# A change to a kernel

A Trainium2 kernel in raw Bass. Each change is traced through the code before it is run; then its result is given, and at the end why.

## The inputs

From the reference program:

~~~python
D_MODEL = 1024
BATCH = 1
SEQ = 256
DEPTH = 2
POOL_WIDTH = D_MODEL // 4
POOL_WINDOWS = (2, 4, 8, 16)
POOL_GROUPS = len(POOL_WINDOWS)
POOL_GROUP_DIM = POOL_WIDTH // POOL_GROUPS
CONV_WIDTH = D_MODEL // 4
CONV_K = 3
HEAD_DIM = 64
ATTN_HEADS = 8
ATTN_WIDTH = ATTN_HEADS * HEAD_DIM
ROPE_DIM = HEAD_DIM // 4
ROPE_THETA = 500000.0
MOBA_BLOCK = 256
MOBA_TOPK = 3
Q_CHUNK = 32
N_BRANCH = 3
IN_WIDTH = POOL_WIDTH + 3 * CONV_WIDTH + 3 * ATTN_WIDTH + N_BRANCH * D_MODEL
D_FF = -(-8 * D_MODEL // (3 * 256)) * 256
EPS = 1e-6
NEG = -1e30
POS_OFFSET_MAX = 1024
CHUNK = 64
Q_BLOCK = 128
MLA_HEADS = 8
DIFF_HEADS = 4
FOX_HEADS = 4
D_MIX = (MLA_HEADS + DIFF_HEADS + FOX_HEADS) * HEAD_DIM
MLA_Q_RANK = 384
MLA_KV_RANK = 256
MLA_NOPE = 64
MLA_ROPE = 32
MLA_V = HEAD_DIM
DIFF_QK = HEAD_DIM // 2
DIFF_V = HEAD_DIM
DIFF_ROT = DIFF_QK // 4
DIFF_W = DIFF_HEADS * HEAD_DIM
FOX_W = FOX_HEADS * HEAD_DIM
N_EXPERTS = 16
N_GROUPS = 4
GROUP_SIZE = N_EXPERTS // N_GROUPS
def setup_inputs(seed=0):
    out = dict(first_inputs(seed))
    for name, value in second_inputs(seed + 1).items():
        if name != "x":
            out[name + "_2"] = value
    return out
def setup_inputs(seed=0):
    import zlib
    import numpy as np
    out = dict(_drawn_inputs(seed))
    spreads = {}
    factors = {'q_norm_w': 4.896,
     'k_norm_w': 3.933,
     'mla_q_norm_g_2': 8.0,
     'mla_kv_norm_g_2': 6.269,
     'diff_lam_q1_2': 3.51,
     'diff_lam_k1_2': 6.007,
     'diff_subln_g_2': 2.831}
    for name, (base, spread) in spreads.items():
        noise = np.random.default_rng([zlib.crc32(name.encode()), seed]).standard_normal(out[name].shape)
        drawn = base * np.exp(spread * noise) if base else spread * noise
        out[name] = jnp.asarray(drawn.astype(out[name].dtype))
    for name, factor in factors.items():
        out[name] = (out[name] * factor).astype(out[name].dtype)
    return out
~~~

## The kernel

This version passes the check below. Parts that the changes do not touch are left out, as marked.

~~~python
from contextlib import ExitStack
import numpy as np
import concourse.bass as bass
from concourse import mybir
F32 = mybir.dt.float32
F32R = mybir.dt.float32r
I32 = mybir.dt.int32
ALU = mybir.AluOpType
ACT = mybir.ActivationFunctionType
AX = mybir.AxisListType
P = 128
T = 256
D = 1024
KD = D // P
NT = T // P
LAYERS = 2
COLS = 512
UNITS = 4 * COLS
RAW = 3
SPLIT = 3
EPS = 1e-6
HEADS = 8
HD = 64
ROT = 16
# ... lines 25 to 53 left out
G_LAYER = len(RING1)
# ... lines 55 to 73 left out
MH, MQ, MN = 8, 96, 64
DH, DW, DROT = 4, 32, 8
FH, FW = 4, 66
NE, FE = 16, 512
ALPHA = (2 * LAYERS) ** 0.25
CAP = 64
# ... lines 80 to 84 left out
S2_OUT = S2_UKV + 2
S2_MOE = S2_OUT + 4
# ... lines 87 to 96 stand in the diff
J2_MOE = J2_OUT + 2
# ... lines 98 to 102 left out
AJ = MH + 2 * DH + FH
JOBS = [MH + i for i in range(2 * DH)] + list(range(MH)) + [MH + 2 * DH + i for i in range(FH)]
FIRST_DIFF, FIRST_MLA, FIRST_FOX = 0, 2 * DH, 2 * DH + MH
# ... lines 106 to 116 left out
    def __init__(self, sem, per, prime=0, per2=0):
        self.sem, self.per, self.prime, self.per2 = sem, per, prime, per2
    def at(self, l, k):
        return self.sem, l * self.per + (k + self.prime)
    def at2(self, l, k):
        return self.sem, l * self.per2 + (k + self.prime + LAYERS * self.per)
# ... lines 123 to 144 left out
def constants():
    ident = np.eye(P, dtype=np.float32)
# ... lines 147 to 162 left out
    return {"c_fold": fold, "c_ident": ident, "c_mask": mask, "c_mask2": mask2, "c_tri": tri, "c_count": count.reshape(P, 2 * T),
            "c_slot": rows(np.tile(np.arange(1, CAP + 1), 2).astype(np.float32)), "c_freq": rows(freq), "c_order": rows(order), "c_lam": rows(lam)}
def program(nc, A, out):
    with ExitStack() as top:
        def sb(name, shape, dt=F32, ctx=top):
            return ctx.enter_context(nc.sbuf_tensor(name, shape, dt))
        def sem(name):
            return top.enter_context(nc.semaphore(name))
        def counted(name, per, prime=0, per2=0):
            return Count(sem(name), per, prime, per2)
        gp = top.enter_context(nc.psum_tensor("gp", [P, 2, NT, COLS], F32))
        mp = top.enter_context(nc.psum_tensor("mp", [P, 4, COLS], F32))
# ... lines 175 to 183 left out
        xt_lo = sb("xt_lo", [P, KD, T], F32R, ctx=turned)
        turned.close()
# ... lines 186 to 193 stand in the diff
        NF = (ROT + KR + DROT) // 2
# ... lines 195 to 244 left out
        two = ExitStack()
# ... lines 246 to 251 left out
        h_lo = sb("h_lo", [P, NT, D], F32R, ctx=two)
# ... lines 253 to 257 left out
        subg = sb("subg", [P, LAYERS, HD], ctx=two)
# ... lines 259 to 265 stand in the diff
        lamt = sb("lamt", [P, 2, DW], ctx=two)
# ... lines 267 to 271 left out
        pr = sb("pr", [P, NT, IN2], ctx=two)
# ... lines 273 to 275 left out
# ... lines 276 to 282 stand in the diff
# ... lines 283 to 293 left out
        dg = sb("dg", [P, NT, NE], ctx=two)
        slots = sb("slots", [P, 2 * CAP], ctx=two)
        key = sb("key", [P, NT, NE], ctx=two)
# ... lines 297 to 306 left out
        sc2 = sb("sc2", [P, 3, 3 * P], ctx=heads)
        pt2 = sb("pt2", [P, 3 * P], ctx=heads)
# ... lines 309 to 332 stand in the diff
# ... lines 333 to 358 left out
# ... lines 359 to 371 stand in the diff
# ... lines 372 to 395 left out
# ... lines 396 to 408 stand in the diff
# ... lines 409 to 417 left out
        y_taken = counted("y_taken", 0, 0, 4)
        chosen = counted("chosen", 0, 0, 1)
        chosen_sum = counted("chosen_sum", 0, 0, 1)
# ... lines 421 to 439 stand in the diff
        v_chain = sem("v_chain")
# ... lines 441 to 478 left out
        def expert_weights(l, e, i):
            if i < 4:
                rows = A["exp_w_gate_2" if i % 2 == 0 else "exp_w_up_2"][l, e, 4 * P * (i // 2):4 * P * (i // 2 + 1), :]
# ... lines 482 to 487 left out
# ... lines 488 to 499 stand in the diff
            return S2_MOE + (EXP_UNITS - 6 + i if e == NE - 1 else 6 * e + 4 + i)
# ... lines 501 to 522 left out
        MOD_BANK = (0, 1, 0, 0, 0, 2)
        MOD_COL = (0, 0, 0, 0, KD, 0)
        bank_gu, bank_y, bank_tr, bank_xg = gp[:, 0, 0, :], gp[:, 0, 1, :], gp[:, 1, 0, :], gp[:, 1, 1, :]
# ... lines 526 to 533 stand in the diff
        def chunks_of_tile(bank):
            return bank.rearrange("p (k t) -> p k t", k=4)
# ... lines 536 to 539 left out
        def _(sp):
            sp.dma_start(ident[:, :], A["c_ident"]).then_inc(ident_in, 16)
            sp.dma_start(crows[:, :], A["c"][0].rearrange("(a p) -> a p", p=P)).then_inc(c_in, 16)
# ... lines 543 to 562 left out
            for l in range(LAYERS):
                for g, item in enumerate(RING1):
# ... lines 565 to 569 left out
                    if item[0] == "ada" and item[1] >= 6 * ADA:
                        sp.sem_inc(column_0, 1)
                        if l < LAYERS - 1:
                            load_group(item, l, g)
                        else:
                            sp.sem_inc(landed[g % RAW].sem, 16)
                    else:
                        load_group(item, l, g)
            for l in range(LAYERS):
# ... lines 579 to 587 stand in the diff
                for s in range(S2_MOE):
# ... lines 589 to 659 left out
        def _(act):
# ... lines 661 to 820 left out
            for l in range(LAYERS):
                def split(s, l=l):
                    _, units, cols = weights2(s, l)
                    part, there, _, before = ring2(s)
# ... lines 825 to 834 left out
                def take(q, dst):
                    act.wait_ge(*w_used.at2(l, job2_end(q) + 1))
                    act.activation(dst, gp[:, q % 2, 0, 0:dst.shape[-1]], ACT.Copy).then_inc(pair_free[q % 2].sem, 1)
# ... lines 838 to 841 left out
                def attend(i):
                    if turned_here(i):
                        act.wait_ge(*t2_done.at2(l, turn_of(i) + 1))
                        w = turn_width(i)
# ... lines 846 to 861 stand in the diff
# ... lines 862 to 919 left out
                for b in (1, 3):
                    act.wait_ge(*tr_done.at2(l, X2_H + b + 1))
                    act.activation(xf[:, 2 * b:2 * b + 2, :], chunks(mp[:, b, :]), ACT.Copy).then_inc(xf_act.sem, 1)
# ... lines 923 to 925 left out
                def last_use(e, i):
                    _, _, read, before = ring2(unit_at(e, i))
# ... lines 928 to 948 stand in the diff
# ... lines 949 to 951 left out
                def every_expert():
                    with act.Fori(0, NE) as e:
                        act.wait_ge(*gu_done.at2(l, e + 1))
# ... lines 955 to 961 stand in the diff
# ... lines 962 to 964 left out
                with act.Else():
# ... lines 966 to 972 stand in the diff
                    split(1, l + 1)
        @block.vector
        def _(dve):
            chain = [0]
            def link(ins, base=0):
                chain[0] += 1
# ... lines 979 to 985 stand in the diff
                dve.wait_ge(*landed[g % RAW].at(l, 16 * (g // RAW + 1)))
# ... lines 987 to 1434 left out
            for l in range(LAYERS):
# ... lines 1436 to 1458 left out
                def attend(i):
# ... lines 1460 to 1477 stand in the diff
                                dst = oa[:, t, HD * job:HD * (job + 1)]
                            elif job < MH + 2 * DH:
# ... lines 1480 to 1483 left out
# ... lines 1484 to 1490 stand in the diff
# ... lines 1491 to 1495 left out
                    dve.tensor_reduce(lame[:, :], lamt[:, :, :], AX.X, ALU.add).then_inc(lam_sum.sem, 1)
# ... lines 1497 to 1537 left out
# ... lines 1538 to 1544 stand in the diff
                    if stage == 2:
                        lk(dve.tensor_reduce(rt[:, 0:pairs].rearrange("p (t h) -> p t h", t=NT), od[:, :, :].rearrange("p t (h d) -> p t h d", d=HD), AX.X, ALU.add))
                        dve.tensor_scalar(rv[:, 0:pairs], rt[:, 0:pairs], 1.0 / HD, EPS, ALU.mult, ALU.add).then_inc(rv2_ready.sem, 1)
                    if stage == 3:
                        reciprocal_root(pairs, rs2_ready.at2(l, 2), lk)
                        lk(dve.tensor_tensor(d1h, d1h, rr[:, 0:pairs].rearrange("p (t h) -> p t h", t=NT).unsqueeze(3).broadcast_to((P, NT, DH, HD)), ALU.mult))
                        dve.tensor_tensor(d1h, d1h, subc[:, :].unsqueeze(1).unsqueeze(1).broadcast_to((P, NT, DH, HD)), ALU.mult).then_inc(oa_ready.sem, 1)
# ... lines 1552 to 1683 left out
                lk(dve.tensor_scalar(many[:, :], many[:, :], float(CAP), None, ALU.is_gt))
                dve.tensor_copy(dense_i[:, :], many[:, :]).then_inc(flag_ready.sem, 1)
# ... lines 1686 to 1724 stand in the diff
                        for j in range(2):
                            ins = dve.scalar_tensor_tensor(out=by_pairs(cen[:, t, :], j), in0=in_pairs(x[:, t, :], j), scalar=ALPHA,
                                                           in1=by_pairs(y, j), op0=ALU.mult, op1=ALU.add)
                            ins.then_inc(y_taken.sem, 1)
                    dve.wait_ge(*y_taken.at2(l, 4))
# ... lines 1730 to 1734 left out
                def every_expert():
# ... lines 1736 to 1744 left out
                    with dve.Fori(0, NE) as e:
# ... lines 1746 to 1754 left out
                        for n in range(2):
                            ys = cen[:, :, COLS * n:COLS * (n + 1)]
# ... lines 1757 to 1763 stand in the diff
# ... lines 1764 to 1773 left out
        def _(pe):
# ... lines 1775 to 1977 left out
            for l in range(LAYERS):
# ... lines 1979 to 2031 left out
                def scores(j):
                    w = job_width(JOBS[j])
# ... lines 2034 to 2058 stand in the diff
                    if turned_here(i):
# ... lines 2060 to 2064 left out
                for s in range(S2_UQ):
# ... lines 2066 to 2073 left out
                    if s == 8:
                        pe.wait_ge(*mla_ready.at2(l, 1))
                        for b in range(3):
                            turn(mp[:, b, :], pr, 2 * P * b, 2 if b < 2 else 1).then_inc(tr_done.sem, 1)
# ... lines 2078 to 2081 left out
                    attend(s - S2_UQ + 1)
# ... lines 2083 to 2089 stand in the diff
                attend(AJ + 2)
                pe.wait_ge(*ft_lo.at2(l, X2_O + 2))
                product(S2_OUT)
# ... lines 2093 to 2099 stand in the diff
                product(S2_OUT + 2, (0,)).then_inc(tile_done.sem, 1)
                product(S2_OUT + 3, (0,)).then_inc(tile_done.sem, 1)
# ... lines 2102 to 2129 left out
                for t in range(NT):
                    mm = pe.matmul(small[:, 2 * NE:3 * NE], ones[:, :], picked[:, t, :], start=t == 0, stop=t == 1)
                mm.then_inc(chosen_sum.sem, 1)
# ... lines 2133 to 2143 stand in the diff
                        part, there, read, before = ring2(unit_at(e, i + n))
                        pe.wait_ge(*there.at2(l, 16 * (before + 1)))
                        units.append((parts_of(part, 4, COLS), read))
                    for c in range(4):
                        for n, (w, read) in enumerate(units):
                            columns = slice(CAP * order[n], CAP * (order[n] + 1))
                            mm = pe.matmul(bank[columns, :], a[:, chunk0 + c, column0:column0 + CAP], w[:, c, :],
                                           start=first and c == 0, stop=last and c == 3)
# ... lines 2152 to 2158 stand in the diff
                        part, there, read, before = ring2(unit_at(e, i))
                        pe.wait_ge(*there.at2(l, 16 * (before + 1)))
                        w = parts_of(part, 2, D)
                        for c in range(2):
                            chunk = 2 * (i - 4) + c
                            for n in range(2):
                                mm = pe.matmul(bank_y[CAP * n:CAP * (n + 1), :], ag[:, CAP * chunk:CAP * (chunk + 1)], w[:, c, COLS * n:COLS * (n + 1)],
                                               start=chunk == 0, stop=chunk == 3)
# ... lines 2167 to 2207 stand in the diff
                        pe.wait_ge(*ax_ready.at2(l, e))
                        gate_up(e, 0)
# ... lines 2210 to 2215 stand in the diff
                        down(e - 1)
# ... lines 2217 to 2219 left out
                    scatter(NE - 1).then_inc(y_done.sem, 1)
                    for c in (gu_done, ab2_turned, down_done):
                        pe.sem_inc(c.sem, NE)
                def every_expert():
                    for e in range(NE):
                        pe.wait_ge(*y_added.at2(l, e + 1))
                        for i in range(6):
# ... lines 2227 to 2233 left out
                            part, there, read, before = ring2(unit_at(e, i))
# ... lines 2235 to 2248 left out
                            if i in (3, 5):
                                done = (gu_done, down_done)[i // 5]
                                mm.then_inc(done.sem, 1)
                                pe.wait_ge(*done.at2(l, e + 1))
# ... lines 2253 to 2259 stand in the diff
                dense = pe.value_load(dense_i[0:1, 0:1], min_val=0, max_val=1)
# ... lines 2261 to 2269 left out
def kernel(**inputs):
# ... lines 2271 to 2278 left out
    for name, a in arrays.items():
        A[name.removeprefix("in_")] = nc.dram_tensor(name, a.shape, mybir.dt.from_np(a.dtype), kind="ExternalInput").ap()
# ... lines 2281 to 2283 left out
~~~

## The check

Each version is built for the chip and then run in the instruction-level simulator with its race detector on. The run must end, and the outputs must be finite and agree with the reference within bounds. A version can fail by a data race, a semaphore race, a deadlock, NaN or inf, wrong values, a read of memory that it has not written, or a refusal by the build. The simulator fills memory that was never written with NaN and refuses most reads of bytes that still belong to an earlier tile.

## Change 1, to the kernel above

~~~diff
--- before.py
+++ after.py
@@ -87,10 +87,13 @@
 S2_LAYER = S2_MOE
 assert S2_MOE % SPLIT == 0 and SPLIT == RAW
 EXP_UNITS = 6 * NE
-DEEP = 4 * RAW
-TURNS = EXP_UNITS // DEEP
-assert EXP_UNITS % DEEP == 0
-GROUP = 8
+LATE = 2
+SLOTS = LATE + 4 * RAW
+def slot_uses(m):
+    return len(range(m, EXP_UNITS, SLOTS))
+GROUP = 4
+GROUPS = NE // GROUP
+PAIRS = KD // 2
 J2_UQ = IN2_JOBS
 J2_UKV = J2_UQ + 2
 J2_OUT = J2_UKV + 2
@@ -186,8 +189,12 @@
         xfs = ExitStack()
         xf = sb("xf", [P, KD, T], ctx=xfs)
         xfs.close()
-        xg_first = sb("xg_first", [P, KD, GROUP * CAP])
-        ft = sb("ft", [P, 2, 2 * T])
+        xg = sb("xg", [P, 2, KD, GROUP * CAP])
+        fts = ExitStack()
+        ft = sb("ft", [P, 2, 2 * T], ctx=fts)
+        fts.close()
+        yx_hi = sb("yx_hi", [P, COLS], F32R)
+        yx_lo = sb("yx_lo", [P, COLS], F32R)
         ident = sb("ident", [P, P])
         ones = sb("ones", [P, P])
         mask = sb("mask", [P, 3 * P])
@@ -259,7 +266,10 @@
         fbias = sb("fbias", [P, LAYERS, FH], ctx=two)
         rw = sb("rw", [P, KD, 32], ctx=two)
         fold = sb("fold", [P, NE], ctx=two)
-        lparts = sb("lparts", [P, T], ctx=two)
+        routed = ExitStack()
+        lparts = sb("lparts", [P, T], ctx=routed)
+        routed.close()
+        back = sb("back", [P, T], F32R, ctx=two)
         rbias = sb("rbias", [P, NE], ctx=two)
         cgc = sb("cgc", [P, CQ + CKV], ctx=two)
         subc = sb("subc", [P, HD], ctx=two)
@@ -276,7 +286,7 @@
         rt1 = sb("rt1", [P, NT * MH * KR], ctx=latent)
         rt2 = sb("rt2", [P, NT * MH * KR], ctx=latent)
         latent.close()
-        xg_second = sb("xg_second", [P, KD, GROUP * CAP], ctx=two)
+        raw_late = sb("raw_late", [P, LATE, UNITS], ctx=two)
         nmax2 = sb("nmax2", [P, 3, NT], ctx=two)
         rsum2 = sb("rsum2", [P, 3, NT], ctx=two)
         rinv2 = sb("rinv2", [P, 3, NT], ctx=two)
@@ -309,24 +319,25 @@
         heads.close()
         raw_more = sb("raw_more", [P, RAW, UNITS], ctx=two)
         h_hi = sb("h_hi", [P, NT, D], F32R, ctx=two)
-        pick = sb("pick", [P, NT, GROUP * CAP], F32R, ctx=two)
+        pick = sb("pick", [P, 2, NT, GROUP * CAP], F32R, ctx=two)
         two.close()
         sg2, ab2 = pr[:, :, 0:COLS], pr[:, :, COLS:2 * COLS]
-        ag, yx = pr[:, 0, COLS:COLS + 4 * CAP], pr[:, 0, D:D + COLS]
+        ag = pr[:, 0, COLS:COLS + 4 * CAP]
         gx, ax = pr[0:CAP, 1, 0:COLS], pr[0:CAP, 1, COLS:D]
-        place = pr[:, :, D + COLS:D + COLS + 2 * CAP]
-        xg = (xg_first, xg_second)
-        back = cgc[:, 0:T]
+        gate_rows = pr[:, 0, D:D + 2 * GROUP * CAP].rearrange("p (b n) -> p b n", b=2)
+        gated = pr[:, 1, D:D + NT * GROUP * CAP].rearrange("p (t n) -> p t n", t=NT)
         oa = cen
         merged = u[:, :, 3 * COLS:5 * COLS]
         o = u[:, :, 0:COLS]
         stationary = {"xt": (xt_hi, xt_lo), "bt": (bt_hi, bt_lo), "at": (at_hi, at_lo)}
-        landed = [counted(f"landed{i}", 16 * G_LAYER // RAW, 0, 16 * (S2_MOE // RAW + TURNS)) for i in range(RAW)]
-        raw_read = [counted(f"raw_read{i}", G_LAYER // RAW, 1, S2_MOE // RAW + TURNS) for i in range(RAW)]
-        landed_more = [counted(f"landed_more{i}", 0, 0, 16 * TURNS) for i in range(RAW)]
-        more_read = [counted(f"more_read{i}", 0, 1, TURNS) for i in range(RAW)]
-        landed_deep = [counted(f"landed_deep{i}", 0, 0, 16 * TURNS) for i in range(2 * RAW)]
-        deep_read = [counted(f"deep_read{i}", 0, 1, TURNS) for i in range(2 * RAW)]
+        landed = [counted(f"landed{i}", 16 * G_LAYER // RAW, 0, 16 * (S2_MOE // RAW + slot_uses(LATE + i))) for i in range(RAW)]
+        raw_read = [counted(f"raw_read{i}", G_LAYER // RAW, 1, S2_MOE // RAW + slot_uses(LATE + i)) for i in range(RAW)]
+        landed_late = [counted(f"landed_late{i}", 0, 0, 16 * slot_uses(i)) for i in range(LATE)]
+        late_read = [counted(f"late_read{i}", 0, 1, slot_uses(i)) for i in range(LATE)]
+        landed_more = [counted(f"landed_more{i}", 0, 0, 16 * slot_uses(LATE + RAW + i)) for i in range(RAW)]
+        more_read = [counted(f"more_read{i}", 0, 1, slot_uses(LATE + RAW + i)) for i in range(RAW)]
+        landed_deep = [counted(f"landed_deep{i}", 0, 0, 16 * slot_uses(LATE + 2 * RAW + i)) for i in range(2 * RAW)]
+        deep_read = [counted(f"deep_read{i}", 0, 1, slot_uses(LATE + 2 * RAW + i)) for i in range(2 * RAW)]
         hi_done = counted("hi_done", S_LAYER, 0, S2_LAYER)
         w_used = counted("w_used", S_LAYER, SPLIT, S2_LAYER)
         pair_free = [counted(f"pair_free{p}", 2 * PAIR_USES[p], 2, 2 * PAIR2_USES[p]) for p in range(2)]
@@ -359,13 +370,13 @@
         pct_done = counted("pct_done", 1)
         pct_taken = counted("pct_taken", 3)
         pads_zero = counted("pads_zero", 2)
-        s_done = counted("s_done", HEADS)
-        s_max = counted("s_max", HEADS)
-        e_done = counted("e_done", 2 * HEADS)
-        pt_done = counted("pt_done", HEADS)
-        pt_taken = counted("pt_taken", HEADS)
-        o_done = counted("o_done", HEADS)
-        o_taken = counted("o_taken", HEADS)
+        s_done = counted("s_done", HEADS, 0, AJ)
+        s_max = counted("s_max", HEADS, 0, AJ)
+        e_done = counted("e_done", 2 * HEADS, 0, 2 * AJ)
+        pt_done = counted("pt_done", HEADS, 0, AJ)
+        pt_taken = counted("pt_taken", HEADS, 0, AJ)
+        o_done = counted("o_done", HEADS, 0, AJ)
+        o_taken = counted("o_taken", HEADS, 0, AJ)
         pooled = counted("pooled", 1)
         gates_ready = counted("gates_ready", 6)
         merged_ready = counted("merged_ready", 2)
@@ -396,13 +407,6 @@
         km_ready = counted("km_ready", 0, 0, 1)
         t2_done = counted("t2_done", 0, 0, TURNED)
         t2_taken = counted("t2_taken", 0, 0, TURNED)
-        s2_done = counted("s2_done", 0, 0, AJ)
-        s2_max = counted("s2_max", 0, 0, AJ)
-        e2_done = counted("e2_done", 0, 0, 2 * AJ)
-        p2_done = counted("p2_done", 0, 0, AJ)
-        p2_taken = counted("p2_taken", 0, 0, AJ)
-        o2_done = counted("o2_done", 0, 0, AJ)
-        o2_taken = counted("o2_taken", 0, 0, AJ)
         oa_ready = counted("oa_ready", 0, 0, 1)
         logits_done = counted("logits_done", 0, 0, 1)
         rsc_ready = counted("rsc_ready", 0, 0, 1)
@@ -421,19 +425,22 @@
         flag_ready = counted("flag_ready", 0, 0, 1)
         flag_seen = sem("flag_seen")
         loads = sem("loads")
-        pick_ready = counted("pick_ready", 0, 0, NT * NE // GROUP)
-        gathered = counted("gathered", 0, 0, 2 * KD)
-        xg_dve = counted("xg_dve", 0, 0, KD // 2 + KD)
-        xg_act = counted("xg_act", 0, 0, KD // 2)
+        pick_ready = counted("pick_ready", 0, 0, NT * GROUPS)
+        gathered = counted("gathered", 0, 0, PAIRS * GROUPS)
+        xg_dve = counted("xg_dve", 0, 0, PAIRS // 2 + PAIRS * (GROUPS - 1))
+        xg_act = counted("xg_act", 0, 0, PAIRS // 2)
+        gated_ready = counted("gated_ready", 0, 0, GROUPS)
+        gates_summed = counted("gates_summed", 0, 0, GROUPS)
+        gate_rows_ready = counted("gate_rows_ready", 0, 0, GROUPS)
         hh_ready = counted("hh_ready", 0, 0, 2)
         hl_ready = counted("hl_ready", 0, 0, 2)
         silux = counted("silux", 0, 0, NE)
         ax_ready = counted("ax_ready", 0, 0, NE)
-        place_ready = counted("place_ready", 0, 0, NE)
         ax_turned = counted("ax_turned", 0, 0, NE)
-        back_ready = counted("back_ready", 0, 0, NE)
+        back_ready = counted("back_ready", 0, 0, 2 * NE)
         ag_ready = counted("ag_ready", 0, 0, NE)
-        yx_ready = counted("yx_ready", 0, 0, NE)
+        yx_hi_ready = counted("yx_hi_ready", 0, 0, NE)
+        yx_lo_ready = counted("yx_lo_ready", 0, 0, NE)
         y_done = counted("y_done", 0, 0, 1)
         out_done = sem("out_done")
         rows_free = sem("rows_free")
@@ -488,12 +495,17 @@
         def ring2(n):
             if n < S2_MOE:
                 return raw[:, n % RAW], landed[n % RAW], raw_read[n % RAW], n // RAW
-            turns, m = divmod(n - S2_MOE, DEEP)
+            turns, m = divmod(n - S2_MOE, SLOTS)
+            if m < LATE:
+                return raw_late[:, m], landed_late[m], late_read[m], turns
+            m -= LATE
             if m < RAW:
                 return raw[:, m], landed[m], raw_read[m], S2_MOE // RAW + turns
             if m < 2 * RAW:
                 return raw_more[:, m - RAW], landed_more[m - RAW], more_read[m - RAW], turns
             return raw_deep[:, m - 2 * RAW], landed_deep[m - 2 * RAW], deep_read[m - 2 * RAW], turns
+        def tokens_of(group, c):
+            return xg[:, group % 2, 2 * c:2 * c + 2, :].rearrange("p k n -> p (k n)")
         def unit_at(e, i):
             if i < 4:
                 return S2_MOE + (i if e == 0 else 6 * e - 2 + i)
@@ -526,8 +538,8 @@
         small = bank_tr
         turned_banks = [mp[:, b, :] for b in range(4)]
         out_banks = [gp[:, 0, 0, :], gp[:, 0, 1, :], mp[:, 2, :], mp[:, 3, :]]
-        first_banks = (bank_xg, bank_tr, bank_y, bank_gu, bank_xg, bank_tr, bank_y, bank_xg)
-        assert NE == 2 * GROUP and KD == GROUP and GROUP * CAP == COLS
+        first_banks = (bank_gu, bank_y, bank_tr, bank_xg)
+        assert PAIRS == GROUP and 2 * GROUP * CAP == COLS
         abt = sg2
         def chunks(bank):
             return bank.rearrange("p (k t) -> p k t", k=2)
@@ -579,9 +591,12 @@
                 def load(n, src):
                     part, there, read, before = ring2(n)
                     units, cols = src.shape[1:]
-                    if n == S2_MOE + RAW:
+                    if n == S2_MOE:
+                        sp.wait_ge(*km_ready.at2(l, 1))
+                        sp.wait_ge(*w_used.at2(l, S2_OUT))
+                    if n == S2_MOE + LATE + RAW:
                         sp.wait_ge(*oa_ready.at2(l, 1))
-                    if n == S2_MOE + 2 * RAW:
+                    if n == S2_MOE + LATE + 2 * RAW:
                         sp.wait_ge(*w_used.at2(l, S2_MOE))
                     sp.wait_ge(*read.at2(l, before))
                     sp.dma_start(parts_of(part, units, cols), src).then_inc(there.sem, 16)
@@ -846,16 +861,16 @@
                         act.activation(qkt[0:w, turn_of(i) % 2, :], mp[0:w, 0, :], ACT.Copy).then_inc(t2_taken.sem, 1)
                     j = i - 2
                     if 0 <= j < AJ:
-                        act.wait_ge(*s2_max.at2(l, j + 1))
+                        act.wait_ge(*s_max.at2(l, j + 1))
                         if j >= 3:
-                            act.wait_ge(*o2_taken.at2(l, j - 2))
+                            act.wait_ge(*o_taken.at2(l, j - 2))
                         for t, (a, b) in enumerate(((0, P), (P, 3 * P))):
                             act.activation(sc2[:, j % 3, a:b], sc2[:, j % 3, a:b], ACT.Exp, bias=nmax2[:, j % 3, t:t + 1],
-                                           accum_out=rsum2[:, j % 3, t:t + 1]).then_inc(e2_done.sem, 1)
+                                           accum_out=rsum2[:, j % 3, t:t + 1]).then_inc(e_done.sem, 1)
                     j = i - 3
                     if 0 <= j < AJ:
-                        act.wait_ge(*p2_done.at2(l, j + 1))
-                        act.activation(pt2[:, :], mp[:, 2, 0:3 * P], ACT.Copy).then_inc(p2_taken.sem, 1)
+                        act.wait_ge(*pt_done.at2(l, j + 1))
+                        act.activation(pt2[:, :], mp[:, 2, 0:3 * P], ACT.Copy).then_inc(pt_taken.sem, 1)
                 high_x(X2_IN)
                 for s in range(S2_UQ):
                     split(s + 2)
@@ -928,21 +943,27 @@
                     return read.at2(l, before + 1)
                 def take_turned(e):
                     act.wait_ge(*ax_turned.at2(l, e + 1))
-                    act.activation(back, bank_tr[:, T:2 * T], ACT.Copy).then_inc(back_ready.sem, 1)
-                    act.activation(ag, bank_tr[:, 0:T], ACT.Copy).then_inc(ag_ready.sem, 1)
+                    for half in range(2):
+                        act.activation(back[CAP * half:CAP * (half + 1), :], bank_tr[0:CAP, T:2 * T], ACT.Copy).then_inc(back_ready.sem, 1)
+                def take_gates(group):
+                    act.wait_ge(*gates_summed.at2(l, group + 1))
+                    act.activation(gate_rows[:, group % 2, :], bank_xg[:, 0:GROUP * CAP], ACT.Copy).then_inc(gate_rows_ready.sem, 1)
                 def silu_x(e):
                     act.wait_ge(*last_use(e, 3))
                     act.activation(gx, bank_gu[CAP:2 * CAP, :], ACT.Silu).then_inc(silux.sem, 1)
                 def result(e):
                     act.wait_ge(*last_use(e, 5))
-                    act.activation(yx, bank_y, ACT.Copy).then_inc(yx_ready.sem, 1)
+                    act.activation(yx_hi[:, :], bank_y, ACT.Copy).then_inc(yx_hi_ready.sem, 1)
                 def gathered_experts():
-                    for c in range(1, KD, 2):
+                    for c in range(1, PAIRS, 2):
                         act.wait_ge(*gathered.at2(l, c + 1))
-                        act.activation(xg[0][:, c, :], first_banks[c], ACT.Copy).then_inc(xg_act.sem, 1)
+                        act.activation(tokens_of(0, c), first_banks[c], ACT.Copy).then_inc(xg_act.sem, 1)
+                    take_gates(0)
                     silu_x(0)
                     for e in range(1, NE):
                         take_turned(e - 1)
+                        if e % GROUP == 2 and e // GROUP + 1 < GROUPS:
+                            take_gates(e // GROUP + 1)
                         silu_x(e)
                         result(e - 1)
                     take_turned(NE - 1)
@@ -955,7 +976,7 @@
                         act.activation(sg2, gp[:, 0, :, :], ACT.Silu).then_inc(silu2_done.sem, 1)
                         act.wait_ge(*ab2_turned.at2(l, e + 1))
                         act.activation(abt, mp[:, 0:2, :], ACT.Copy).then_inc(abt_taken.sem, 1)
-                    for c, n in ((silux, NE), (back_ready, NE), (ag_ready, NE), (yx_ready, NE), (xg_act, KD // 2)):
+                    for c, n in ((silux, NE), (back_ready, 2 * NE), (yx_hi_ready, NE), (xg_act, PAIRS // 2), (gate_rows_ready, GROUPS)):
                         act.sem_inc(c.sem, n)
                 act.wait_ge(*flag_ready.at2(l, 1))
                 act.sem_inc(loads, 1)
@@ -966,7 +987,7 @@
                     every_expert()
                 if l < LAYERS - 1:
                     for slot_read in deep_read:
-                        act.wait_ge(*slot_read.at2(l, TURNS))
+                        act.wait_ge(*slot_read.at2(l, slot_read.per2))
                     split(0, l + 1)
                 layer_norm_root(rv2_ready.at2(l, 5))
                 if l < LAYERS - 1:
@@ -979,7 +1000,7 @@
                 assert chain[0] < CHAIN
                 ins.then_inc(v_chain, 1)
                 dve.wait_ge(v_chain, base + chain[0])
-            for slot_read in more_read + deep_read:
+            for slot_read in late_read + more_read + deep_read:
                 dve.sem_inc(slot_read.sem, slot_read.prime)
             def ada(n, g, l, lk):
                 vec, i = divmod(n, ADA)
@@ -1460,18 +1481,18 @@
                     j = i - 1
                     if 0 <= j < AJ:
                         scale, m = job_operands(JOBS[j])[3:]
-                        dve.wait_ge(*s2_done.at2(l, j + 1))
+                        dve.wait_ge(*s_done.at2(l, j + 1))
                         if j >= 3:
-                            dve.wait_ge(*p2_done.at2(l, j - 2))
+                            dve.wait_ge(*pt_done.at2(l, j - 2))
                         lk(dve.scalar_tensor_tensor(out=sc2[:, j % 3, :], in0=mp[:, 1, 0:3 * P], scalar=scale,
                                                     in1=m[:, :], op0=ALU.mult, op1=ALU.add))
                         dve.tensor_reduce(nmax2[:, j % 3, 0:1], sc2[:, j % 3, 0:P], AX.X, ALU.max, negate=True)
-                        dve.tensor_reduce(nmax2[:, j % 3, 1:2], sc2[:, j % 3, P:3 * P], AX.X, ALU.max, negate=True).then_inc(s2_max.sem, 1)
+                        dve.tensor_reduce(nmax2[:, j % 3, 1:2], sc2[:, j % 3, P:3 * P], AX.X, ALU.max, negate=True).then_inc(s_max.sem, 1)
                     j = i - 4
                     if 0 <= j < AJ:
-                        dve.wait_ge(*e2_done.at2(l, 2 * j + 2))
+                        dve.wait_ge(*e_done.at2(l, 2 * j + 2))
                         lk(dve.reciprocal(rinv2[:, j % 3, :], rsum2[:, j % 3, :]))
-                        dve.wait_ge(*o2_done.at2(l, j + 1))
+                        dve.wait_ge(*o_done.at2(l, j + 1))
                         job = JOBS[j]
                         for t in range(NT):
                             if job < MH:
@@ -1484,7 +1505,7 @@
                             ins = dve.tensor_scalar(dst, mp[:, 3, HD * t:HD * (t + 1)], rinv2[:, j % 3, t:t + 1], None, ALU.mult)
                             if t == 0:
                                 lk(ins)
-                        ins.then_inc(o2_taken.sem, 1)
+                        ins.then_inc(o_taken.sem, 1)
                 def small_parameters():
                     dve.wait_ge(params2_in, PARAMS2)
                     lk(dve.tensor_copy(cgc[:, :], cg[:, l:l + 1, :].rearrange("p a n -> p (a n)")))
@@ -1538,7 +1559,7 @@
                 pairs = NT * DH
                 def difference(stage):
                     if stage == 0:
-                        dve.wait_ge(*o2_taken.at2(l, FIRST_MLA))
+                        dve.wait_ge(*o_taken.at2(l, FIRST_MLA))
                         lk(dve.scalar_tensor_tensor(out=d1, in0=od[:, :, :], scalar=nlam[:, :], in1=d1, op0=ALU.mult, op1=ALU.add))
                     if stage == 1:
                         lk(dve.tensor_tensor(od[:, :, :], d1, d1, ALU.mult))
@@ -1686,39 +1707,66 @@
                 lk(dve.tensor_tensor(key[:, :, :], small[:, 0:NT * NE].rearrange("p (t n) -> p t n", t=NT),
                                      rank[:, :, :].rearrange("p (t g) i -> p t (g i)", t=NT), ALU.mult))
                 def select(group):
-                    if group:
-                        dve.wait_ge(*gathered.at2(l, KD * group))
+                    if group >= 2:
+                        dve.wait_ge(*ax_turned.at2(l, GROUP * (group - 1)))
                     shape = (P, GROUP, CAP)
                     for t in range(NT):
-                        dve.tensor_tensor(pick[:, t, :].rearrange("p (r n) -> p r n", r=GROUP),
+                        dve.tensor_tensor(pick[:, group % 2, t, :].rearrange("p (r n) -> p r n", r=GROUP),
                                           slots[:, 0:CAP].unsqueeze(1).broadcast_to(shape),
                                           key[:, t, GROUP * group:GROUP * (group + 1)].unsqueeze(2).broadcast_to(shape),
                                           ALU.is_equal).then_inc(pick_ready.sem, 1)
+                def gate_slots(group):
+                    if group:
+                        dve.wait_ge(*gates_summed.at2(l, group))
+                    dve.wait_ge(*pick_ready.at2(l, NT * (group + 1)))
+                    shape = (P, GROUP, CAP)
+                    for t in range(NT):
+                        ins = dve.tensor_tensor(gated[:, t, :].rearrange("p (r n) -> p r n", r=GROUP),
+                                                pick[:, group % 2, t, :].bitcast(F32).rearrange("p (r n) -> p r n", r=GROUP),
+                                                dg[:, t, GROUP * group:GROUP * (group + 1)].unsqueeze(2).broadcast_to(shape), ALU.mult)
+                    ins.then_inc(gated_ready.sem, 1)
                 select(0)
-                def select_gates(e):
-                    if e:
-                        dve.wait_ge(*ax_turned.at2(l, e))
-                    for t in range(NT):
-                        ins = dve.tensor_scalar(place[:, t, :], slots[:, :], key[:, t, e:e + 1], dg[:, t, e:e + 1],
-                                                ALU.is_equal, ALU.mult)
-                    ins.then_inc(place_ready.sem, 1)
                 def take_tokens(group, c, bank):
-                    dve.wait_ge(*gathered.at2(l, KD * group + c + 1))
-                    dve.tensor_copy(xg[group][:, c, :], bank).then_inc(xg_dve.sem, 1)
+                    dve.wait_ge(*gathered.at2(l, PAIRS * group + c + 1))
+                    dve.tensor_copy(tokens_of(group, c), bank).then_inc(xg_dve.sem, 1)
                 def gate_up(e):
                     _, _, read, before = ring2(unit_at(e, 3))
                     dve.wait_ge(*read.at2(l, before + 1))
                     dve.wait_ge(*silux.at2(l, e + 1))
                     dve.tensor_tensor(ax, gx, bank_gu[0:CAP, :], ALU.mult).then_inc(ax_ready.sem, 1)
+                def gate_turned(e):
+                    dve.wait_ge(*ax_turned.at2(l, e + 1))
+                    dve.wait_ge(*gate_rows_ready.at2(l, e // GROUP + 1))
+                    r = CAP * (e % GROUP)
+                    gate = gate_rows[:, (e // GROUP) % 2, r:r + CAP].unsqueeze(1).broadcast_to((P, 4, CAP))
+                    dve.tensor_tensor(ag.rearrange("p (c n) -> p c n", c=4), bank_tr[:, 0:T].rearrange("p (c n) -> p c n", c=4),
+                                      gate, ALU.mult).then_inc(ag_ready.sem, 1)
+                def low_result(e):
+                    dve.wait_ge(*yx_hi_ready.at2(l, e + 1))
+                    dve.tensor_tensor(yx_lo[:, :], bank_y, yx_hi[:, :].bitcast(F32), ALU.subtract).then_inc(yx_lo_ready.sem, 1)
                 def gathered_experts():
-                    for c in range(0, KD, 2):
+                    for c in range(0, PAIRS, 2):
                         take_tokens(0, c, first_banks[c])
+                    gate_slots(0)
                     select(1)
-                    for e in range(NE):
-                        select_gates(e)
+                    gate_up(0)
+                    take_tokens(1, 0, bank_xg)
+                    for e in range(1, NE):
+                        if e >= 2:
+                            low_result(e - 2)
+                        gate_turned(e - 1)
+                        following = e // GROUP + 1
+                        if following < GROUPS:
+                            if e % GROUP == 0:
+                                select(following)
+                            if e % GROUP == 1:
+                                gate_slots(following)
                         gate_up(e)
-                        if e < KD:
-                            take_tokens(1, e, bank_xg)
+                        if following < GROUPS:
+                            take_tokens(following, e % GROUP, bank_xg)
+                    low_result(NE - 2)
+                    gate_turned(NE - 1)
+                    low_result(NE - 1)
                     dve.wait_ge(*y_done.at2(l, 1))
                     for t in range(NT):
                         y = mp[:, 2 * t:2 * t + 2, :].rearrange("p a n -> p (a n)")
@@ -1757,7 +1805,8 @@
                             dve.tensor_tensor(ys, ys, gp[:, n, :, :], ALU.add).then_inc(y_halves.sem, 1)
                         dve.wait_ge(*y_halves.at2(l, e * 2 + 2))
                         dve.sem_inc(y_added.sem, 1)
-                    for c, n in ((pick_ready, NT * (NE // GROUP - 1)), (xg_dve, KD // 2 + KD), (ax_ready, NE), (place_ready, NE), (y_taken, 4)):
+                    for c, n in ((pick_ready, NT * (GROUPS - 1)), (xg_dve, PAIRS // 2 + PAIRS * (GROUPS - 1)), (gated_ready, GROUPS),
+                                 (ax_ready, NE), (ag_ready, NE), (yx_lo_ready, NE), (y_taken, 4)):
                         dve.sem_inc(c.sem, n)
                 dve.wait_ge(*flag_ready.at2(l, 1))
                 dve.sem_inc(loads, 1)
@@ -2034,25 +2083,25 @@
                     r = DW * ((j - FIRST_DIFF) % TOGETHER) if FIRST_DIFF <= j < FIRST_MLA else 0
                     pe.wait_ge(*t2_taken.at2(l, turn_of(j) + 1))
                     if j:
-                        pe.wait_ge(*s2_max.at2(l, j))
+                        pe.wait_ge(*s_max.at2(l, j))
                     qk = qkt[r:r + w, turn_of(j) % 2, :]
                     pe.matmul(mp[:, 1, 0:P], qk[:, 0:P], qk[:, T:T + P], start=True, stop=True)
-                    pe.matmul(mp[:, 1, P:3 * P], qk[:, P:T], qk[:, T:2 * T], start=True, stop=True).then_inc(s2_done.sem, 1)
+                    pe.matmul(mp[:, 1, P:3 * P], qk[:, P:T], qk[:, T:2 * T], start=True, stop=True).then_inc(s_done.sem, 1)
                 def turn_p(j):
-                    pe.wait_ge(*e2_done.at2(l, 2 * j + 2))
+                    pe.wait_ge(*e_done.at2(l, 2 * j + 2))
                     if j:
-                        pe.wait_ge(*p2_taken.at2(l, j))
+                        pe.wait_ge(*pt_taken.at2(l, j))
                     for a in range(3):
                         mm = pe.transpose(mp[:, 2, P * a:P * (a + 1)], sc2[:, j % 3, P * a:P * (a + 1)], ident[:, :])
-                    mm.then_inc(p2_done.sem, 1)
+                    mm.then_inc(pt_done.sem, 1)
                 def weigh(j):
-                    pe.wait_ge(*p2_taken.at2(l, j + 1))
+                    pe.wait_ge(*pt_taken.at2(l, j + 1))
                     if j:
-                        pe.wait_ge(*o2_taken.at2(l, j))
+                        pe.wait_ge(*o_taken.at2(l, j))
                     v = job_operands(JOBS[j])[2]
                     pe.matmul(mp[:, 3, 0:HD], pt2[:, 0:P], v[:, 0, :], start=True, stop=True)
                     pe.matmul(mp[:, 3, HD:2 * HD], pt2[:, P:2 * P], v[:, 0, :], start=True, stop=False)
-                    pe.matmul(mp[:, 3, HD:2 * HD], pt2[:, 2 * P:3 * P], v[:, 1, :], start=False, stop=True).then_inc(o2_done.sem, 1)
+                    pe.matmul(mp[:, 3, HD:2 * HD], pt2[:, 2 * P:3 * P], v[:, 1, :], start=False, stop=True).then_inc(o_done.sem, 1)
                 def attend(i):
                     if 0 <= i - 1 < AJ:
                         scores(i - 1)
@@ -2083,7 +2132,7 @@
                 for i in range(BETWEEN, AJ + 1):
                     attend(i)
                 pe.wait_ge(*pair_free[0].at2(l, 10))
-                pe.wait_ge(*o2_taken.at2(l, FIRST_FOX))
+                pe.wait_ge(*o_taken.at2(l, FIRST_FOX))
                 for b in range(2):
                     turn(out_banks[b], oa, 2 * P * b).then_inc(tr_done.sem, 1)
                 attend(AJ + 1)
@@ -2093,7 +2142,7 @@
                 attend(AJ + 3)
                 product(S2_OUT + 1)
                 pe.wait_ge(*oa_ready.at2(l, 1))
-                pe.wait_ge(*o2_taken.at2(l, AJ))
+                pe.wait_ge(*o_taken.at2(l, AJ))
                 for b in range(2, 4):
                     turn(out_banks[b], oa, 2 * P * b).then_inc(tr_done.sem, 1)
                 pe.wait_ge(*ft_lo.at2(l, X2_O + 4))
@@ -2133,11 +2182,21 @@
                 def gather(group, c, bank):
                     if c == 0:
                         pe.wait_ge(*pick_ready.at2(l, NT * (group + 1)))
+                    for k in range(2):
+                        for t in range(NT):
+                            for h in (h_hi, h_lo):
+                                mm = pe.matmul(bank[:, GROUP * CAP * k:GROUP * CAP * (k + 1)], h[:, t, P * (2 * c + k):P * (2 * c + k + 1)],
+                                               pick[:, group % 2, t, :], start=t == 0 and h is h_hi, stop=t == 1 and h is h_lo)
+                    mm.then_inc(gathered.sem, 1)
+                def sum_gates(group):
+                    pe.wait_ge(*gated_ready.at2(l, group + 1))
+                    if group == 0:
+                        pe.wait_ge(*xg_act.at2(l, PAIRS // 2))
+                    else:
+                        pe.wait_ge(*xg_dve.at2(l, PAIRS // 2 + PAIRS * (group - 1) + 2))
                     for t in range(NT):
-                        for h in (h_hi, h_lo):
-                            mm = pe.matmul(bank, h[:, t, P * c:P * (c + 1)], pick[:, t, :],
-                                           start=t == 0 and h is h_hi, stop=t == 1 and h is h_lo)
-                    mm.then_inc(gathered.sem, 1)
+                        mm = pe.matmul(bank_xg[:, 0:GROUP * CAP], ones[:, :], gated[:, t, :], start=t == 0, stop=t == NT - 1)
+                    mm.then_inc(gates_summed.sem, 1)
                 def side_by_side(e, i, a, chunk0, column0, order, bank, first, last):
                     units = []
                     for n in range(2):
@@ -2152,7 +2211,7 @@
                             if c == 3:
                                 mm.then_inc(read.sem, 1)
                 def gate_up(e, half):
-                    side_by_side(e, 2 * half, xg[e // GROUP], 4 * half, CAP * (e % GROUP), (1, 0), bank_gu, half == 0, half == 1)
+                    side_by_side(e, 2 * half, xg[:, (e // GROUP) % 2], 4 * half, CAP * (e % GROUP), (1, 0), bank_gu, half == 0, half == 1)
                 def down(e):
                     pe.wait_ge(*ag_ready.at2(l, e + 1))
                     for i in range(4, 6):
@@ -2167,41 +2226,47 @@
                         mm.then_inc(read.sem, 1)
                 def turn_gathered(e):
                     pe.wait_ge(*ax_ready.at2(l, e + 1))
-                    pe.wait_ge(*place_ready.at2(l, e + 1))
+                    r = CAP * (e % GROUP)
                     for t in range(NT):
-                        pe.transpose(bank_tr[:, T + P * t:T + P * (t + 1)], place[:, t, :], ident[:, :])
+                        pe.transpose(bank_tr[0:CAP, T + P * t:T + P * (t + 1)],
+                                     pick[:, (e // GROUP) % 2, t, r:r + CAP].bitcast(F32), ident[:, :])
                     for c in range(4):
                         mm = pe.transpose(bank_tr[:, CAP * c:CAP * (c + 1)], ax[:, P * c:P * (c + 1)], ident[0:CAP, 0:CAP])
                     mm.then_inc(ax_turned.sem, 1)
                 def scatter(e):
-                    pe.wait_ge(*yx_ready.at2(l, e + 1))
-                    pe.wait_ge(*back_ready.at2(l, e + 1))
+                    pe.wait_ge(*yx_hi_ready.at2(l, e + 1))
+                    pe.wait_ge(*yx_lo_ready.at2(l, e + 1))
+                    pe.wait_ge(*back_ready.at2(l, 2 * e + 2))
                     for t in range(NT):
-                        for half in range(2):
-                            rows = slice(CAP * half, CAP * (half + 1))
-                            mm = pe.matmul(mp[:, 2 * t + half, :], back[rows, P * t:P * (t + 1)], yx[rows, :], start=e == 0, stop=e == NE - 1)
+                        for y in (yx_hi, yx_lo):
+                            for half in range(2):
+                                rows = slice(CAP * half, CAP * (half + 1))
+                                mm = pe.matmul(mp[:, 2 * t + half, :], back[rows, P * t:P * (t + 1)], y[rows, :],
+                                               start=e == 0 and y is yx_hi, stop=e == NE - 1 and y is yx_lo)
                     return mm
                 def tokens_ready(e, half):
                     if e == 0:
-                        pe.wait_ge(*xg_act.at2(l, 2 * half + 2))
-                        pe.wait_ge(*xg_dve.at2(l, 2 * half + 2))
-                    if e == GROUP:
-                        pe.wait_ge(*xg_dve.at2(l, 4 * half + 8))
+                        pe.wait_ge(*xg_act.at2(l, half + 1))
+                        pe.wait_ge(*xg_dve.at2(l, half + 1))
+                    elif e % GROUP == 0:
+                        pe.wait_ge(*xg_dve.at2(l, PAIRS // 2 + PAIRS * (e // GROUP - 1) + 2 * half + 2))
                 def next_group(e):
-                    if e < KD:
-                        pe.wait_ge(*xg_dve.at2(l, KD // 2 + e))
-                        gather(1, e, bank_xg)
+                    group, c = e // GROUP + 1, e % GROUP
+                    if group < GROUPS:
+                        if c or group > 1:
+                            pe.wait_ge(*xg_dve.at2(l, PAIRS // 2 + PAIRS * (group - 1) + c))
+                        if c in (0, 2):
+                            pe.wait_ge(*gate_rows_ready.at2(l, group if c == 0 else group + 1))
+                        gather(group, c, bank_xg)
                 def gathered_experts():
                     pe.wait_ge(*hl_ready.at2(l, NT))
-                    for c in range(KD):
-                        if c >= 4:
-                            before = first_banks[:c].index(first_banks[c]) if c < 7 else 4
-                            taken = xg_act if before % 2 else xg_dve
-                            pe.wait_ge(*taken.at2(l, before // 2 + 1))
+                    for c in range(PAIRS):
                         gather(0, c, first_banks[c])
-                    for half in range(2):
-                        tokens_ready(0, half)
-                        gate_up(0, half)
+                    tokens_ready(0, 0)
+                    gate_up(0, 0)
+                    sum_gates(0)
+                    tokens_ready(0, 1)
+                    gate_up(0, 1)
                     next_group(0)
                     for e in range(1, NE):
                         tokens_ready(e, 0)
@@ -2210,6 +2275,8 @@
                         if e >= 2:
                             scatter(e - 2)
                         turn_gathered(e - 1)
+                        if e % GROUP == 2 and e // GROUP + 1 < GROUPS:
+                            sum_gates(e // GROUP + 1)
                         tokens_ready(e, 1)
                         gate_up(e, 1)
                         next_group(e)
@@ -2253,7 +2320,7 @@
                                 pe.sem_inc(read.sem, 1)
                             else:
                                 mm.then_inc(read.sem, 1)
-                    for c, n in ((gathered, 2 * KD), (ax_turned, NE), (y_done, 1)):
+                    for c, n in ((gathered, PAIRS * GROUPS), (gates_summed, GROUPS), (ax_turned, NE), (y_done, 1)):
                         pe.sem_inc(c.sem, n)
                 pe.wait_ge(*flag_ready.at2(l, 1))
                 pe.sem_inc(loads, 1)
~~~

### Trace

1. Hunks in order.
- Constants: `SLOTS`=14, `slot_uses`, `GROUP` 8→4, `GROUPS`=4, `PAIRS`=4.
- SBUF: `xg` [P,2,8,256]; `yx_hi`, `yx_lo` (F32R) over freed `ft`; `back` (F32R) over freed `lparts`; `raw_late` in place of `xg_second`; `pick` double-buffered; `gate_rows`, `gated` views of `pr`.
- Semaphores: ring counts by `slot_uses`; `*2_done` family merged into stage-one semaphores with `per2`; new `gated_ready`, `gates_summed`, `gate_rows_ready`, `yx_hi_ready`, `yx_lo_ready`.
- `ring2`, `tokens_of`, `first_banks` of four.
- SP: new waits at `S2_MOE`.
- ACT: renames, `take_turned` copies `back` only, `take_gates`, `result` writes `yx_hi`, skip counts.
- DVE: priming, renames, `select`, `gate_slots`, `gate_turned`, `low_result`, skip counts.
- PE: renames, `gather`, `sum_gates`, `turn_gathered`, `scatter`, waits, skip counts.

2. Ring. 96 = 6·14 + 12, so slots 0–11 are used 7 times and slots 12–13 six times; each count takes its own `slot_uses`. `raw_late` is 2·2048·4 = 16384 B, equal to the old `xg_second` (8·512·4). `late_read` is primed by DVE. `slot_read.at2(l, slot_read.per2)` is one short of the last read, as `TURNS` was; the surrounding lines are left out.

3. Merged semaphores. `at2` adds `LAYERS * self.per`, so `s_done.at2(0,1)` = 17 after 16 stage-one increments; `e_done.at2(0,2)` = 34 after 32. The values continue upward without overlap.

4. Skip counts. ACT skips `back_ready` 32, `gate_rows_ready` 4, `xg_act` 2; DVE skips `pick_ready` 6 (plus 2 from `select(0)`), `xg_dve` 14, `ag_ready` 16; PE skips `gathered` 16, `gates_summed` 4. Each equals its `per2`.

5. Space and aliases. `xg` stays 16384 B, `pick` stays 4096 B, `ft` 4096 B equals `yx_hi`+`yx_lo`, `lparts` 1024 B equals `back`. No growth. The last readers of `ft` and `lparts` are in omitted lines.

6. Who shares `bank_tr` after `turn_gathered`? PE writes `bank_tr[0:CAP, T + P * t:...]` and `bank_tr[:, CAP * c:...]`, then `mm.then_inc(ax_turned.sem, 1)`. Before the change ACT alone read both halves. Now:
- ACT `take_turned(e)`: `act.wait_ge(*ax_turned.at2(l, e + 1))`, then two reads of `bank_tr[0:CAP, T:2 * T]`.
- DVE `gate_turned(e)`: `dve.wait_ge(*ax_turned.at2(l, e + 1))`, `gate_rows_ready` ≥ e//4+1, then a read of `bank_tr[:, 0:T]`.
`bank_tr` is `gp[:, 1, 0, :]`, 512 fp32, one bank. ACT covers partitions 0–63, DVE 0–127: quadrants 0 and 1 are common. For e=0: `gate_rows_ready` 1 comes from `take_gates(0)`, which precedes `take_turned(0)`; both engines are released by `ax_turned` 1. For e=5: DVE first runs `low_result(4)`, waiting `yx_hi_ready` 5 from `result(4)`, and ACT's next instruction is `take_turned(5)`. DVE never waits on `back_ready`, ACT never on `ag_ready`. The Trainium skill's page "PSUM — Partial Sum Buffer" says a ScalarE read and a VectorE read of one bank and quadrant collide even on disjoint columns. The two reads are unordered on every trip from e=0, a bank conflict by that rule.

7. Is `bank_tr` free for the next transposes? `turn_gathered(e)` follows `down(e-1)` (waits `ag_ready` e) and `scatter(e-1)` (waits `back_ready` 2e) in PE's program. Both readers of trip e−1 have finished. For e=0 the bank held first-group pair 2, taken by DVE; `ax_ready` 1 follows that copy on DVE, but as a separate later instruction whose own wait chain passes `tokens_ready(0, 1)`, `xg_dve` ≥ 2. Closed by that wait.

8. `bank_y`. `down(e)` writes it; ACT `result(e)` and now DVE `low_result(e)` read it, in order through `yx_hi_ready`. Does `down(e)` wait for `low_result(e-1)`? PE runs `scatter(e-1)` in iteration e+1, before that iteration's `down(e)`, and `scatter` waits `yx_lo_ready` e. Ordered. `result(e)` overwrites `yx_hi` after `last_use(e, 5)`, incremented by a matmul later than `scatter(e-1)`; matmuls complete in program order per the Trainium skill's page "TensorE: Matmul & The Clock Gate".

9. `back`. `take_turned(e)` waits `ax_turned` e+1, whose transposes follow `scatter(e-1)` on PE, so the overwrite is ordered. `scatter(e)` waits 2e+2, both halves.

10. `bank_xg`, run by hand.
- `sum_gates(0)` waits `xg_act` 2: pair 3 in `bank_xg` is ACT's second copy.
- `next_group(0)`: c=0, group 1, waits `gate_rows_ready` 1.
- e=1: waits `xg_dve` 3 (`take_tokens(1,0)` is the third increment).
- e=2: `sum_gates(1)` waits `xg_dve` 4; `next_group(2)` waits `gate_rows_ready` 2.
- e=3: waits 5. e=4: group 2, waits 6. e=11: group 3, c=3, waits 13.
Every overwrite follows its reader. In `gather` the k=1 `start` clears bank bits after the k=0 group is complete, so nothing accumulates wrongly.

11. Cycles? In iteration 2, ACT does `take_turned(1)`, then `take_gates(1)`, waiting on `sum_gates(1)`, which needs `gated_ready` 2 (DVE iteration 1, before `gate_up(1)`) and `xg_dve` 4 (after `gather(1,1)` in PE iteration 1). Both are available. `select(2)` at e=4 waits `ax_turned` 4, already met by `gate_turned(3)`. No cycle.

12. Double buffers. `pick[:, 0]` is rewritten by `select(2)` after `turn_gathered(3)`; `gate_slots(0)` read it long before, covered by `gated_ready` through PE. `xg[:, 0]` is rewritten by `take_tokens(2,0)` after `gathered` 9, issued after `gate_up(4,1)`, past expert 3's reads. `gate_rows[:, 0]` is rewritten by `take_gates(2)` at e=6; its last reader `gate_turned(3)` precedes `ag_ready` 4, awaited by `down(3)`, earlier on PE than `sum_gates(2)`. `gated` is guarded by `gates_summed` ≥ group.

13. `scatter` operands. Both row tiles write separate banks `2 * t + half`; `yx_hi` and `yx_lo` of one half use the same row tile. `back` and `y` both start at partition 64 for half 1. New here is float32r on both operands with 64 rows; the Trainium skill does not say whether that form is refused at a row offset. The `bitcast(F32)` transpose writes 64 partitions by 128 fp32 columns, a legal PSUM dtype. `gate_turned` takes one PSUM input.

14. Values. The gate moves from `place` to `ag`: `ones`·`gated` yields each slot's gate on all partitions, multiplied into the four chunks; `back` is the 0/1 selection duplicated on both halves. The product is unchanged, provided `IN2` ≥ 1536, which the old `yx` view needed.

15. Weighing. Counts, cycles and buffer reuse close. The open fault is step 6: ACT and DVE read one bank and quadrant, released by the same increment with no wait between them, from expert 0 on whenever the gathered branch is taken. A build refusal of the float32r scatter would come earlier but no printed rule demands it. The forecast is a PSUM bank conflict on `bank_tr`; a pass remains if the detector ignores read against read.

Verdict before the run: it fails with a data race (chance of passing: 27 in 100).

### Result

The version failed with a data race.

~~~text
PsumBankConflict: PSUM bank conflict (core 0): DVE READ(gp) and the earlier Activation READ(gp) both use PSUM bank 2, partitions 0-31, and nothing orders them: the earlier instruction is Activation instruction #473 and engine DVE is only synchronized with Activation instructions through #471.
Prior Instruction I-2104 : ACT Activation out=[dt.float32r@back_set+16384:[[256, 64], [1, 256]]] in=[dt.float32@gp_set+1280:[[2048, 64], [1, 256]], 0, 1, 0] func=ActivationFunctionType.Copy  update:S[back_ready]++1
Current Instruction I-4883 : DVE TensorTensor wait:S[gate_rows_ready]>=1 out=[dt.float32@pr_set+512:[[4424, 128], [1, 256]]] in=[dt.float32@gp_set+1024:[[2048, 128], [1, 256]], dt.float32@pr_set+1024:[[4424, 128], [0, 4], [1, 64]]] op=AluOpType.mult  update:S[ag_ready]++1
~~~

## Trying a fix

Step 6 found this: Activation #473 is the second `back` copy of `take_turned`, DVE I-4883 is `gate_turned`, bank 2 is `bank_tr`. DVE knows Activation only through #471. A repair can order the reads; `back_ready` at 2e+2 counts both copies.

~~~diff
--- before.py
+++ after.py
@@ -1738,4 +1738,5 @@
                     dve.wait_ge(*ax_turned.at2(l, e + 1))
                     dve.wait_ge(*gate_rows_ready.at2(l, e // GROUP + 1))
+                    dve.wait_ge(*back_ready.at2(l, 2 * e + 2))
                     r = CAP * (e % GROUP)
                     gate = gate_rows[:, (e // GROUP) % 2, r:r + CAP].unsqueeze(1).broadcast_to((P, 4, CAP))
~~~

Both ACT reads now finish before `gate_turned(e)` reads the bank, and `down(e)` still holds the next transposes behind `ag_ready`. `take_turned(e)` waits for nothing that `gate_turned(e)` supplies, so no cycle arises; the skip count of 32 is unchanged. The remaining risk is a fault hidden behind the first: `raw_late`, `yx_hi` and `back` reuse memory whose earlier users stand partly in left-out lines. A pass is likelier than not. Chance of passing: 73 in 100.

The patched version passed the check.

The run confirms that the added wait removes the report and brings no deadlock or wrong value; on a chip the patched version was not run. It cures the fault, with no more order than the rule asks: the change stays whole, and only the overlap of the two reads is given up. The opposite order, with `take_turned` waiting for `ag_ready`, is another place to mend. Step 6 needed no left-out line. In the try, the place of the last expert's calls on PE stands in the left-out lines 2217 to 2219, as do parts of the memory reuse that it names as a risk in other left-out lines; there it rests on the passing run.

## Why change 1 failed

The rule, from the page that step 6 names: two engines that access one bank and quadrant at the same time collide, read against read and on disjoint columns included. Before the change both copies stood in `take_turned` on ScalarE alone, so one engine's queue kept them apart.

A chip would be harmed when the reads overlap: by that page, status 1004 and wrong data in colliding reads (not run).

The trace in hindsight. Step 6 decided it. Its case for e=5 holds: `gate_turned(5)` runs in iteration 6 after `low_result(4)`. The counts of step 10 also recount correctly. One claim of step 2 is false: `slot_read.at2(l, slot_read.per2)` is not "one short of the last read". `at2` adds the prime of 1 with which DVE starts the semaphore, so the wait is met by the last read itself, the same value as `read.at2(l, before + 1)` for the slot's last use. The error did not touch the verdict.

The runs settle both doubts of step 15: the checker counts read against read, and the build accepts the float32r `scatter`, which the patched version keeps. Step 2 also says that the lines around the `slot_read` wait are left out, but those next to it stand in the diff, as does the priming of `deep_read`. Step 5 left open the last readers of `ft` and `lparts`, in left-out lines; the patch changes none of them, and its run shows no report there.

To carry over. When a change gives a PSUM bank a second engine, reading or writing, check each pair of accesses that share a quadrant for a wait, or a chain of waits, from the end of one to the start of the other. Waiting on the same producer increment does not order them, and disjoint columns within one bank and quadrant do not help.
